# A change to a kernel

A Trainium2 kernel in raw Bass. Each change is traced through the code before it is run; then its result is given, and at the end why.

## The inputs

From the reference program:

~~~python
D_MODEL = 1024
BATCH = 1
SEQ = 512
DEPTH = 1
CHUNK = 64
D_MIX = D_MODEL
HEAD_DIM = 64
ATT_WIDTH = 3 * D_MIX // 8
ATT_HEADS = ATT_WIDTH // HEAD_DIM
ATT_PAST_CHUNKS = 8
ATT_BAND = (ATT_PAST_CHUNKS + 1) * CHUNK
REL_CLIP = 128
ML_WIDTH = 3 * D_MIX // 8
ML_HEADS = ML_WIDTH // HEAD_DIM
CONV_WIDTH = 4
GLA_WIDTH = D_MIX - ATT_WIDTH - ML_WIDTH
GLA_HEADS = 4
GLA_DV = GLA_WIDTH // GLA_HEADS
GLA_DK = GLA_DV // 2
GLA_KW = GLA_HEADS * GLA_DK
GLA_RANK = 16
GLA_TAU = 16.0
IN_SPLITS = (ATT_WIDTH, ATT_WIDTH, ATT_WIDTH, ATT_WIDTH,
             ML_WIDTH, ML_WIDTH, ML_WIDTH, ML_WIDTH, ML_HEADS, ML_HEADS, ML_WIDTH,
             GLA_KW, GLA_KW, GLA_WIDTH, GLA_RANK, GLA_WIDTH)
D_IN = sum(IN_SPLITS)
EPS = 1e-6
NEG = -1e30
MLA_HEADS = 8
QK_NOPE_DIM = 64
QK_ROPE_DIM = 32
QK_HEAD_DIM = QK_NOPE_DIM + QK_ROPE_DIM
V_HEAD_DIM = 64
Q_LORA_RANK = 256
KV_LORA_RANK = 128
ROPE_THETA = 10000.0
Q_BLOCK = 128
MLA_OUT = MLA_HEADS * V_HEAD_DIM
RWKV_HEADS = 8
def setup_inputs(seed=0):
    out = dict(first_inputs(seed))
    for name, value in second_inputs(seed + 1).items():
        if name != "x":
            out[name + "_2"] = value
    return out
def setup_inputs(seed=0):
    import zlib
    import numpy as np
    out = dict(_drawn_inputs(seed))
    spreads = {}
    factors = {'b_alpha': 2.772,
     'rel_bias': 7.004,
     'q_norm_g_2': 3.966,
     'kv_norm_g_2': 3.301,
     'mla_out_g_2': 4.472,
     'rwkv_w2_2': 8.0,
     'rwkv_a0_2': 4.002,
     'rwkv_a2_2': 4.034,
     'rwkv_k_k_2': 8.0,
     'rwkv_k_a_2': 5.991,
     'rwkv_gn_g_2': 6.605,
     'rwkv_gn_b_2': 7.302,
     'router_b_2': 3.964,
     'exp_b1_2': 8.0,
     'exp_b2_2': 6.427,
     'ln2_g_2': 2.809,
     'ln2_b_2': 2.863}
    for name, (base, spread) in spreads.items():
        noise = np.random.default_rng([zlib.crc32(name.encode()), seed]).standard_normal(out[name].shape)
        drawn = base * np.exp(spread * noise) if base else spread * noise
        out[name] = __import__('jax').numpy.asarray(drawn.astype(out[name].dtype))
    for name, factor in factors.items():
        out[name] = (out[name] * factor).astype(out[name].dtype)
    return out
~~~

## The kernel

This version passes the check below. Parts that the changes do not touch are left out, as marked.

~~~python
import math
from contextlib import ExitStack
import concourse.bass as bass
import concourse.mybir as mybir
import numpy as np
ALU = mybir.AluOpType
ACT = mybir.ActivationFunctionType
AX = mybir.AxisListType
F32 = mybir.dt.float32
BF16 = mybir.dt.bfloat16
F32R = mybir.dt.float32r
I32 = mybir.dt.int32
U32 = mybir.dt.uint32
P = 128
SEQ = 512
D = 1024
TT = SEQ // P
DT = D // P
NEG = -1e30
CHUNK = 64
HD = 64
# ... lines 22 to 30 left out
GDK = 32
# ... lines 32 to 34 left out
RMS_EPS = 1e-6
QL, KVL, ROPE, NOPE, VD = 256, 128, 32, 64, 64
QK = NOPE + ROPE
NH = 8
MLA_IN = QL + KVL + ROPE
RW = 512
RH = 8
# ... lines 42 to 47 left out
E = 32
# ... lines 49 to 53 left out
CAP = 128
# ... lines 55 to 63 left out
        self.sem = nc.alloc_semaphore(name=name)
# ... lines 65 to 72 left out
        self.sem = nc.alloc_semaphore(name=name)
# ... lines 74 to 82 left out
        self.banks = ctx.enter_context(nc.psum_tensor("banks", [P, NBANK, 512], F32))
        self.far = ExitStack()
        self.x = ctx.enter_context(nc.sbuf_tensor("x_tokens", [P, TT, D], F32))
        self.ident = ctx.enter_context(nc.sbuf_tensor("ident", [P, P], F32))
# ... lines 87 to 148 left out
        for place, piece in (beside[who] if beside else ()):
# ... lines 150 to 279 left out
def mixers(c, A, mod, b1_parts, unused_rows, y, vec, rows_in):
# ... lines 281 to 283 left out
    def own(name, step=1):
        signals.append(Signal(nc, "mix_" + name, step))
        return signals[-1]
# ... lines 287 to 335 left out
    squares, roots, inverses, normed = (own("sums_of_squares"), own("roots"), own("inverse_roots"),
                                        own("rows_normalised"))
# ... lines 338 to 354 left out
    gates_made, gated = own("gates_made"), own("gated")
    w_in, c_in, c_ready, half_added, summed = ([own(f"ada_{i}_in", 16) for i in range(2)], own("c_in", 16), own("silu_c"), own("ada_added"),
                                               own("ada_summed"))
    half_scaled = own("ada_scaled")
    row_in, row_done, row_stored = [own(f"ada_b_{i}_in", 16) for i in range(2)], own("mod_rows_done"), own("mod_stored", 16)
    with ExitStack() as ctx:
        def sb(name, shape, dt=F32):
            return ctx.enter_context(nc.sbuf_tensor(name, shape, dt))
# ... lines 363 to 395 left out
        g_col, stat = sb("norm_col", [P, DT]), sb("mix_stat", [P, 2, TT])
# ... lines 397 to 405 left out
        by_head = lambda v, heads: v.rearrange("p t (h d) -> p t h d", h=heads)
# ... lines 407 to 410 left out
        rows = lambda h: slice(h * GDK, (h + 1) * GDK)
# ... lines 412 to 892 left out
                def gate_rows():
                    dve.wait_ge(c.bias_stored.sem, 16)
                    dve.wait_ge(g_turned.sem, 1)
                    v.tensor_scalar(gi, c.banks[0:H, 5, :], bias_if[:, 0:1], None, ALU.add)
                    c.dve(dve, v.tensor_scalar(gf, c.banks[0:H, 6, :], bias_if[:, 1:2], None, ALU.add))
# ... lines 898 to 1112 left out
def joined(c, name, weights, h, vec, before, after, done_with):
# ... lines 1114 to 1116 left out
    def own(signal, step=1):
        signals.append(Signal(nc, name + "_" + signal, step))
        return signals[-1]
# ... lines 1120 to 1125 left out
    products, taken, weighted, squared = own("products"), own("products_taken"), own("rows_weighted"), own("rows_squared")
    variances, roots, made = own("variances"), own("roots"), own("h_made")
# ... lines 1128 to 1137 left out
    with ExitStack() as ctx:
        def sb(what, shape, dt=F32):
            return ctx.enter_context(nc.sbuf_tensor(name + "_" + what, shape, dt))
# ... lines 1141 to 1146 left out
        junk = spare
        with nc.Block(name) as block:
# ... lines 1149 to 1179 left out
                        sp.dma_start(after["rows"][:, t, :], h[:, t, :]).then_inc(c.rows_stored.sem, 16)
                        if t >= 1:
                            sp.wait_ge(kept.sem, t)
                            sp.dma_start(after["sums"][:, t - 1, :], c.x[:, t - 1, :]).then_inc(c.sums_stored.sem, 16)
                    sp.wait_ge(kept.sem, TT)
                    sp.dma_start(after["sums"][:, TT - 1, :], c.x[:, TT - 1, :]).then_inc(c.sums_stored.sem, 16)
# ... lines 1186 to 1281 left out
                def root(t):
                    act.wait_ge(variances.sem, t + 1)
                    nc.scalar.activation(s_col[:, t:t + 1], s_col[:, t:t + 1], ACT.Sqrt).then_inc(roots.sem, 1)
# ... lines 1285 to 1311 left out
            def _(dve):
# ... lines 1313 to 1331 left out
                def take(t, n):
                    cols = half(n)
                    if entering and n == 0:
                        dve.wait_ge(x_in[t].sem, 16)
                    dve.wait_ge(products.sem, 2 * t + n + 1)
                    bank = c.banks[:, 2 * (t % 2) + n, :]
                    if entering:
                        v.tensor_tensor(c.x[:, t, cols], c.x[:, t, cols], bank, ALU.add).then_inc(taken.sem, 1)
                        dve.wait_ge(taken.sem, 2 * t + n + 1)
                        v.tensor_tensor(h[:, t, cols], c.x[:, t, cols], front[:, cols], ALU.mult).then_inc(weighted.sem, 1)
                    else:
                        v.tensor_tensor(h[:, t, cols], bank, front[:, cols], ALU.mult).then_inc(taken.sem, 1)
                        dve.wait_ge(taken.sem, 2 * t + n + 1)
                        v.scalar_tensor_tensor(out=c.x[:, t, cols], in0=c.x[:, t, cols], scalar=ALPHA, in1=h[:, t, cols],
                                               op0=ALU.mult, op1=ALU.add).then_inc(weighted.sem, 1)
                    dve.wait_ge(weighted.sem, 2 * t + n + 1)
                    return v.bn_stats(stats[:, t, n, :], wide[:, t, cols])
# ... lines 1349 to 1358 left out
                def low_h(t):
                    for b in range(2):
                        dve.wait_ge(h_hi.sem, 2 * t + b + 1)
                        rows = slice(4 * b, 4 * b + 4)
                        v.tensor_tensor(after["hT"][:, 1, rows, tile(t)], fours(c.banks[:, 4 + b, :]),
                                        after["hT"][:, 0, rows, tile(t)], ALU.subtract).then_inc(h_lo.sem, 1)
# ... lines 1365 to 1370 left out
                def make_h(t):
                    dve.wait_ge(roots.sem, t + 1)
# ... lines 1373 to 1377 left out
                def keep_x(t):
# ... lines 1379 to 1382 left out
                    scaled(c.x, wide, t, slice(0, D), shift).then_inc(kept.sem, 1)
# ... lines 1384 to 1405 left out
def hybrid_then_moe(nc, A, out):
    with ExitStack() as ctx:
        c = Core(nc, ctx)
        sums = nc.dram_tensor("token_sums", [SEQ + CAP, D], F32).ap()
# ... lines 1410 to 1428 left out
        small = rwkv_small(nc, raw_free)
        with ExitStack() as heads:
            qT = heads.enter_context(nc.sbuf_tensor("mla_qT", [QK, NH, SEQ], F32))
            kT = heads.enter_context(nc.sbuf_tensor("mla_kT", [QK, NH, SEQ], F32))
# ... lines 1433 to 1451 left out
def second_projection(c, A, hT, lat, raw, qT, kT, v_tok, flat, small, later, done_with):
    nc = c.nc
    signals = []
    def own(signal, step=1):
        signals.append(Signal(nc, "second_" + signal, step))
        return signals[-1]
# ... lines 1458 to 1468 left out
    sums, roots, normed = own("latent_sums"), own("latent_roots"), own("latents_normed")
# ... lines 1470 to 1483 left out
    for _, _, who, _ in uses:
# ... lines 1485 to 1491 left out
    SCALE = QK ** -0.5
    half = ROPE // 2
    with ExitStack() as ctx:
        def sb(what, shape, dt=F32):
            return ctx.enter_context(nc.sbuf_tensor("second_" + what, shape, dt))
# ... lines 1497 to 1499 left out
        gcol, stat = sb("latent_g", [P, 3]), sb("latent_stat", [P, 2, 2, TT])
# ... lines 1501 to 1507 left out
        more = sb("key_squares", [P, 2, SEQ])
        squared = [spread_out[:, i].rearrange("p t s -> p (t s)") for i in range(2)] + [more[:, i, :] for i in range(2)]
        norm, ones_of = small["norm"][:], small["ones_of"][:]
        junk = turned_q[:].rearrange("p a s -> p (a s)").rearrange("p (t n) -> p t n", t=TT)
# ... lines 1512 to 1514 left out
        with nc.Block("second_projection") as block:
            @block.sync
            def _(sp):
# ... lines 1518 to 1528 left out
                for k in range(2):
                    sp.dma_start(uq_nope[:, k, :].rearrange("p (h d) -> p h d", h=NH), uq_dram[:, k, :, 0:NOPE]).then_inc(up_in.sem, 16)
# ... lines 1531 to 1534 left out
            def _(pool):
# ... lines 1536 to 1543 left out
                for place, source in later:
                    pool.dma_start(place, source, **slow).then_inc(c.loaded.sem, 16)
# ... lines 1546 to 1550 left out
            def _(pe):
# ... lines 1552 to 1567 left out
                def give(u):
# ... lines 1569 to 1595 left out
                    elif what in ("turn_a", "turn_b"):
                        pe.wait_ge(arranged.sem, 1)
                        for k in range(2):
                            cols = swapped[:, k, int(what == "turn_b"), 4 * i:4 * i + 4].rearrange("p h e j -> p (h e j)")
# ... lines 1600 to 1625 left out
            def _(act):
# ... lines 1627 to 1638 left out
                def previous(i, b):
                    f = feature[i]
                    act.wait_ge(products.sem, i + 1)
                    nc.scalar.activation(p[:, f, 1:SEQ], c.banks[:, b, 0:SEQ - 1], ACT.Copy,
                                         scale=mu[:, f:f + 1]).then_inc(mixed_in.sem, 1)
# ... lines 1644 to 1646 left out
                def square(f):
# ... lines 1648 to 1650 left out
                    nc.scalar.activation(squared[f], p[:, RP + f, :], ACT.Square,
                                         scale=small["cols"][:, 2, f:f + 1]).then_inc(squares.sem, 1)
                def arrange():
                    act.wait_ge(up_in.sem, 16 * 6)
                    for k in range(2):
                        for kind in range(2):
                            for e in range(2):
                                src = uq_rope[:, k, :, (e + kind) % 2:ROPE:2]
                                last = nc.scalar.activation(swapped[:, k, kind, :, e, :], src, ACT.Copy,
                                                            scale=-SCALE if kind == 1 and e == 0 else SCALE)
                    last.then_inc(arranged.sem, 1)
                def take(u):
                    what, i, _, _ = uses[u]
                    bank = bank_of(u)
                    act.wait_ge(stream.sem, u + 1)
                    if what == "latent":
                        if u == 0:
                            act.wait_ge(gain_in.sem, 32)
                        last = nc.scalar.activation(latT[:, i, :], bank, ACT.Copy, scale=gcol[:, i:i + 1])
                    elif what == "value":
                        last = nc.scalar.activation(v_tok[:, i, :], bank, ACT.Copy)
                    elif what in ("sine", "cosine"):
                        last = nc.scalar.activation(table[:, int(what == "cosine"), :], bank, ACT.Copy)
                    elif what == "norm":
                        nc.scalar.activation(norm.rearrange("p t h -> p (t h)"), bank[:, 0:TT * RH], ACT.Sqrt)
                        last = nc.scalar.activation(p[:, 3 * RP + 1, :], p[:, 3 * RP + 1, :], ACT.Sigmoid)
                    elif what == "key_turn":
                        for h in range(NH):
                            last = nc.scalar.activation(kT[NOPE:QK, h, :], bank[0:ROPE, :], ACT.Copy)
                    else:
                        dst = kT if what == "key" else qT
                        for j in range(2):
                            last = nc.scalar.activation(dst[0:NOPE, 2 * i + j, :], bank[j * NOPE:(j + 1) * NOPE, :], ACT.Copy,
                                                        scale=1.0 if what == "key" else SCALE)
                    last.then_inc(by_act.sem, 1)
                act.wait_ge(sums.sem, 1)
                nc.scalar.activation(stat[:, 1], stat[:, 0], ACT.Sqrt).then_inc(roots.sem, 1)
# ... lines 1688 to 1712 left out
            def _(dve):
# ... lines 1714 to 1758 left out
                def take(u):
                    what, i, _, _ = uses[u]
                    bank = bank_of(u)
                    dve.wait_ge(stream.sem, u + 1)
                    if what == "latent":
                        dve.wait_ge(gain_in.sem, 32)
                        v.tensor_scalar(latT[:, i, :], bank, gcol[:, i:i + 1], None, ALU.mult).then_inc(by_dve.sem, 1)
                    elif what == "value":
                        v.tensor_copy(v_tok[:, i, :], bank).then_inc(by_dve.sem, 1)
                    elif what == "turn_a":
                        if i == 0:
                            dve.wait_ge(by_act.sem, count["act"][sine_at + 2])
                        v.tensor_tensor(turned_q[:, 0, :], bank, table[:, 1, :], ALU.mult).then_inc(by_dve.sem, 1)
                    elif what == "turn_b":
                        v.tensor_tensor(turned_q[:, 1, :], bank, table[:, 0, :], ALU.mult).then_inc(by_dve.sem, 1)
                        dve.wait_ge(by_dve.sem, count["dve"][u + 1])
                        for g in range(4):
                            rows = slice(32 * g, 32 * g + 32)
                            last = v.tensor_tensor(qT[NOPE:QK, 4 * i + g, :], turned_q[rows, 0, :], turned_q[rows, 1, :], ALU.add)
                        c.dve(dve, last)
                    else:
                        dst = kT if what == "key" else qT
                        for j in range(2):
                            src = bank[j * NOPE:(j + 1) * NOPE, :]
                            if what == "key":
                                last = v.tensor_copy(dst[0:NOPE, 2 * i + j, :], src)
                            else:
                                last = v.tensor_scalar(dst[0:NOPE, 2 * i + j, :], src, SCALE, None, ALU.mult)
                        last.then_inc(by_dve.sem, 1)
# ... lines 1788 to 1790 left out
                for t in range(TT):
                    last = v.tensor_tensor_reduce(out=table[:, 0, tile(t)], in0=lat[:, t, QL:QL + KVL], in1=lat[:, t, QL:QL + KVL],
                                                  scale=1.0, scalar=0.0, op0=ALU.mult, op1=ALU.add,
                                                  accum_out=stat[:, 0, 1, t:t + 1])
                c.dve(dve, last)
                v.tensor_scalar(stat[:, 0, 0, :], stat[:, 0, 0, :], 1.0 / QL, RMS_EPS, ALU.mult, ALU.add)
                v.tensor_scalar(stat[:, 0, 1, :], stat[:, 0, 1, :], 1.0 / KVL, RMS_EPS, ALU.mult, ALU.add).then_inc(sums.sem, 1)
                dve.wait_ge(roots.sem, 1)
# ... lines 1799 to 1827 left out
def rwkv_small(nc, ctx):
    def sb(name, shape):
        return ctx.enter_context(nc.sbuf_tensor(name, shape, F32))
    return dict(into=sb("rwkv_into", [P, RP, TT]), outof=sb("rwkv_outof", [P, RP, TT]), bonus=sb("rwkv_bonus", [P, TT, RH]),
                bd=sb("pair_blocks", [P, P]), g2=sb("rwkv_g2", [P, RW]), cols=sb("rwkv_cols", [P, 6, RP]),
                wa2=sb("lora_w", [P, RW]), ones_of=sb("pair_select", [P, 2]), norm=sb("kk_norms", [P, TT, RH]), out_g=sb("mla_out_gain", [P, NH * VD]), stat=sb("lat_stat", [P, 2, TT]))
SMALL_LOADS = 9
IDLE_PRODUCTS = 2
def rwkv_small_loads(A, small):
    flat = lambda name: A[name].rearrange("a n -> (a n)")
    cols, wa2 = small["cols"], small["wa2"]
# ... lines 1839 to 1849 left out
    return dict(ar=w(RP, TT, 2, P), bT=w(RP, SEQ), kT=w(RP, SEQ), inverse=w(TT, RH, P))
def attend_and_prepare(c, raw, qT, kT, v_tok, mix, small, kept, done_with):
    nc = c.nc
    signals = []
    def own(name, step=1):
        signals.append(Signal(nc, "prepare_" + name, step))
        return signals[-1]
# ... lines 1857 to 1861 left out
    into, outof, bonus, bd, wa2, stat, ones_of, norm = (small[name][:] for name in (
# ... lines 1863 to 1867 left out
    select = ar_flat[0:RH, RP * SEQ:RP * SEQ + RW].rearrange("p (f s) -> p f s", f=RP)
    inv_rows = ar_flat[0:RH, RP * SEQ + RW:RP * SEQ + RW + SEQ]
    key_mix, bonus_in = halves(spare, 0), halves(spare, 1)
    junk = lambda t: spare[:, t * NH * VD:(t + 1) * NH * VD]
    order = tuple(range(TT))
    units = [(h, t) for t in order for h in range(NH)]
    n = len(units)
    tile = lambda t: slice(t * P, (t + 1) * P)
# ... lines 1876 to 1882 left out
    e_in, ar_in, F_in = own("before_factors"), own("up_to_factors"), own("inverse_factors")
# ... lines 1884 to 1890 stand in the diff
        room = Carve(sb("prepare_room", [P, 4 * RP * SEQ], side="right")[:])
# ... lines 1892 to 1895 left out
        with nc.Block("attend_and_prepare") as block:
            @block.gpsimd
            def _(pool):
# ... lines 1899 to 1908 left out
                g.affine_select(out=flat_select, in_=flat_select, compare_op=ALU.is_ge, fill=0.0, base=63,
                                pattern=[[-1, RW]], channel_multiplier=64).then_inc(selected.sem, 1)
# ... lines 1911 to 1931 left out
            def _(pe):
# ... lines 1933 to 1946 left out
                def out(i):
# ... lines 1948 to 1950 left out
                    if h == 0 and g >= 2:
                        pe.wait_ge(taken.sem, g - 1)
# ... lines 1953 to 1955 left out
                    last.then_inc(out_ready.sem, 1)
# ... lines 1957 to 1991 left out
                for i in range(2, n + 3):
                    if i in (6, 7):
                        spread_inverses(i - 4)
                    elif i < 10:
                        nc.tensor.matmul(c.banks[:, 5, 0:256], c.ident[:], v_tok[:, 0, 0:256], start=True, stop=True)
# ... lines 1997 to 2001 left out
                    if i - 2 < n:
# ... lines 2003 to 2008 stand in the diff
                    w = (units[i][1] + 1) * P
                    act.wait_ge(turned_p.sem, i + 1)
                    if i >= 2:
                        act.wait_ge(out_ready.sem, i - 1)
                    nc.scalar.activation(pT[:, i % 2, 0:w], c.banks[:, 2 + i % 2, 0:w], ACT.Copy).then_inc(copied_p.sem, 1)
                def exp(i):
                    w = (units[i][1] + 1) * P
                    act.wait_ge(masked.sem, i + 1)
                    nc.scalar.activation(s[:, i % 3, 0:w], s[:, i % 3, 0:w], ACT.Exp, scale=-1.0, bias=top[:, i:i + 1],
                                         accum_out=total[:, i:i + 1]).then_inc(probs.sem, 1)
                def growing(f):
# ... lines 2020 to 2022 left out
                    nc.scalar.activation(e[:, f, :], e[:, f, :], ACT.Exp, scale=DECAY).then_inc(e_in.sem, 1)
                    nc.scalar.activation(ar[:, f, :, 1, :], by_tile(F[:, f, :]), ACT.Exp, scale=DECAY).then_inc(ar_in.sem, 1)
                def shrinking(f):
                    act.wait_ge(ar_in.sem, f + 1)
                    nc.scalar.activation(F[:, f, :], F[:, f, :], ACT.Exp, scale=-DECAY).then_inc(F_in.sem, 1)
# ... lines 2028 to 2031 left out
                for i in range(n + 2):
# ... lines 2033 to 2039 left out
                        shrinking(i - 12)
# ... lines 2041 to 2048 stand in the diff
                def hide(i):
                    w = (units[i][1] + 1) * P
# ... lines 2051 to 2055 left out
                    v.tensor_tensor_reduce(out=s[:, i % 3, 0:w], in0=c.banks[:, i % 2, 0:w], in1=mask[:, SEQ - w:SEQ], scale=-1.0,
                                           scalar=3.0e38, op0=ALU.add, op1=ALU.min,
                                           accum_out=top[:, i:i + 1]).then_inc(masked.sem, 1)
                def take(g):
                    t = order[g]
                    of_tile = slice(g * NH, (g + 1) * NH)
                    dve.wait_ge(probs.sem, (g + 1) * NH)
                    c.dve(dve, v.reciprocal(rinv[:, of_tile], total[:, of_tile]))
                    dve.wait_ge(out_ready.sem, (g + 1) * NH)
                    place = mix[:, t, 0:NH * VD]
# ... lines 2066 to 2073 stand in the diff
                    for t in range(TT):
                        last = v.tensor_tensor_scan(F[:, f, tile(t)], c.ones[:], e[:, f, tile(t)], 0.0, ALU.mult, ALU.add)
# ... lines 2076 to 2081 left out
                def invert_norms():
                    c.dve(dve, v.tensor_scalar(norm, norm, 1e-12, None, ALU.max))
                    v.reciprocal(norm, norm).then_inc(inv_ready.sem, 1)
                def copy_inverses():
                    dve.wait_ge(inv_turned.sem, 1)
                    v.tensor_copy(inv_rows, c.banks[0:RH, 5, :]).then_inc(inv_copied.sem, 1)
# ... lines 2088 to 2116 left out
                for i in range(4, n):
# ... lines 2118 to 2126 left out
                    if i == 20:
                        dve.wait_ge(bonus_ready.sem, 1)
# ... lines 2129 to 2138 stand in the diff
    nc = c.nc
    p = raw[:].rearrange("p (f s) -> p f s", f=RWKV_IN // P)
    v, gate_in = p[:, 2 * RP:3 * RP, :], p[:, 3 * RP + 1, :]
    with ExitStack() as ctx:
        tok = ctx.enter_context(nc.sbuf_tensor("rwkv_tok", [P, 3, TT, RW], F32))
        v_tok, b_tok, k_tok = tok[:, 0], tok[:, 1], tok[:, 2]
        free = Carve(raw[:, 0:3 * RP * SEQ])
        o_tok = free(TT, RW)
# ... lines 2147 to 2153 stand in the diff
    nc = c.nc
    signals = []
    def own(name, step=1):
        signals.append(Signal(nc, "rwkv_" + name, step))
        return signals[-1]
    nt = work(TT, RH, P)
    X0 = work(TT, RH, P)
    bc_mat = work(TT, RH, P)
    staged = free(2, RH, P)
    kv_mat = Carve(X0.rearrange("p t h s -> p (t h s)"))(2, 2, 4, P)
    scale = Carve(staged.rearrange("p a h s -> p (a h s)"))
    scale_next, rhs = scale(TT - 1, RP, P), scale(RW)
    state = free(TT - 1, RP, P)
    B, S = 4, 32
# ... lines 2168 to 2172 left out
    blocks_out, blocks_in = [own(f"blocks_of_tile_{t}_out", 16) for t in range(TT)], own("blocks_in", 16)
    cleared, x_cleared = own("block_inverse_cleared"), own("inverses_cleared")
# ... lines 2175 to 2180 stand in the diff
    scales, rhs_ready, rhs_added, u_ready, u_copied = (own("scales_ready"), own("rhs_ready"), own("rhs_added"), own("u_ready"),
                                                       own("u_copied"))
    s_ready, carried, o_ready, o_added = own("s_ready"), own("carried"), own("o_ready"), own("o_added")
    gains_in, g_ready, g_taken, g_scaled = own("norm_rows_in", 16), own("gates_ready"), own("gates_taken"), own("gates_scaled")
    variances, roots, gated = own("head_variances"), own("head_roots"), own("rows_gated")
    scale_row = bT.rearrange("p f s -> p (f s)").rearrange("p (t n) -> p t n", t=TT)
    shift_row = kT.rearrange("p f s -> p (f s)").rearrange("p (t n) -> p t n", t=TT)
# ... lines 2188 to 2193 stand in the diff
    with ExitStack() as ctx:
        NB = ctx.enter_context(nc.sbuf_tensor("block_rows", [P, S, S], F32))
        XTB = ctx.enter_context(nc.sbuf_tensor("block_inverse_T", [P, S, S], F32))
# ... lines 2197 to 2200 left out
        gains = gate["places"]
        s_head, r_head = ctx.enter_context(nc.sbuf_tensor("head_sums", [P, TT, RH], F32)), ctx.enter_context(
            nc.sbuf_tensor("head_roots", [P, TT, RH], F32))
        y = NB[:].rearrange("p a b -> p (a b)").rearrange("p (r h s) -> p r h s", r=2, h=4)
        u = XTB[:].rearrange("p a b -> p (a b)").rearrange("p (r n) -> p r n", r=2)
        with nc.Block("rwkv_core") as block:
            @block.sync
            def _(sp):
                for i, row in enumerate(gate["gains"]):
                    sp.dma_start(gains[i], row).then_inc(gains_in.sem, 16)
                for t in range(TT):
                    sp.wait_ge(b_raw.sem, 2 * t + 2)
                    for b in range(B):
                        rows = slice(S * b, S * b + S)
                        sp.dma_start(from_blocks[S * b + RH * t:S * b + RH * (t + 1), :].rearrange("h (i c) -> i h c", i=S),
                                     staged[rows, t % 2, :, rows]).then_inc(blocks_out[t].sem, 16)
# ... lines 2217 to 2223 left out
                for t in range(TT):
                    for b in range(B):
                        rows = slice(S * b, S * b + S)
                        sp.dma_start(inverse[rows, t, :, rows], to_rows[S * b + RH * t:S * b + RH * (t + 1), :].rearrange(
                            "h (i c) -> i h c", i=S)).then_inc(inv_in[t].sem, 16)
            @block.gpsimd
            def _(pool):
# ... lines 2231 to 2234 left out
                c.pool(pool, nc.gpsimd.memset(XTB[:], 0.0))
                nc.gpsimd.memset(XTB[:].rearrange("p a b -> p (a b)")[:, 0:S * S:S + 1], 1.0).then_inc(cleared.sem, 1)
# ... lines 2237 to 2246 stand in the diff
                    c.pool(pool, nc.gpsimd.tensor_tensor(scale_next[:, t], bd[:].unsqueeze(1).broadcast_to([P, RP, P]),
                                                         along(outof, t), ALU.mult))
                    nc.gpsimd.tensor_tensor(scale_next[:, t], scale_next[:, t], along(into, t + 1), ALU.mult).then_inc(scales.sem, 1)
                pool.wait_ge(gains_in.sem, 32)
                for t in range(TT):
                    pool.wait_ge(g_taken.sem, t + 1)
                    c.pool(pool, nc.gpsimd.tensor_tensor(by_head(shift_row[:, t]), by_head(v_tok[:, t]),
                                                         gate["bonus"][:, t, :].unsqueeze(2).broadcast_to([P, RH, 64]), ALU.mult))
# ... lines 2255 to 2260 stand in the diff
                    t, q = step_of(i)
                    s = slice(t * P, (t + 1) * P)
# ... lines 2263 to 2269 left out
                def turn_rows(n):
# ... lines 2271 to 2275 left out
                    for f in range(RP):
                        last = nc.tensor.transpose(c.banks[:, 6 + n % 2, f * P:(f + 1) * P], source[:, f, t * P:(t + 1) * P], c.ident[:])
                    last.then_inc(rows_turned.sem, 1)
                for i in range(units + 2):
# ... lines 2280 to 2294 left out
                    if i >= 2:
# ... lines 2296 to 2302 left out
                        for h, f, j, n in heads_of(q):
                            v = v_tok[:, t, h * 64:(h + 1) * 64]
                            nc.tensor.matmul(c.banks[:, 6, h * 64:(h + 1) * 64], kv_mat[:, g % 2, 0, n, :], v, start=True, stop=True)
                            last = nc.tensor.matmul(c.banks[:, 7, h * 64:(h + 1) * 64], kv_mat[:, g % 2, 1, n, :], v,
                                                    start=True, stop=True)
# ... lines 2308 to 2325 stand in the diff
                                     stop=True).then_inc(g_ready.sem, 1)
                pe.wait_ge(mv_copied.sem, TT)
                for i in range(-2, units + 5):
                    if i + 2 < units:
# ... lines 2330 to 2334 left out
                        for h, f, j, n in heads_of(q):
                            last = nc.tensor.transpose(c.banks[:, 6 + i % 2, n * P:(n + 1) * P], inverse[:, g, h, :], c.ident[:])
# ... lines 2337 to 2396 left out
                    if i >= 6 and i % 2 == 0 and (i - 6) // 2 < TT - 1:
# ... lines 2398 to 2401 left out
                        for f in range(RP):
                            out, s = c.banks[:, 6, f * P:(f + 1) * P], slice(f * P, (f + 1) * P)
                            nc.tensor.matmul(out, k_tok[:, t, s], v_tok[:, t, s], start=True, stop=False)
# ... lines 2405 to 2410 left out
            def _(act):
# ... lines 2412 to 2418 left out
                for n in range(3 * TT):
# ... lines 2420 to 2432 stand in the diff
                    act.wait_ge(g_ready.sem, t + 1)
                    nc.scalar.activation(scale_row[:, t, :], c.banks[:, t, :], ACT.Copy).then_inc(g_taken.sem, 1)
                for i in range(-2, units + 5):
                    if i + 2 < units:
                        g, q = step_of(i + 2)
                        act.wait_ge(x0_turned.sem, i + 3)
                        nc.scalar.activation(X0[:, g, 4 * q:4 * q + 4, :], flat_heads(c.banks[:, 6 + i % 2, :]), ACT.Copy).then_inc(x0_copied.sem, 1)
# ... lines 2440 to 2457 left out
                    if i >= 5 and i % 2 == 1 and t < TT:
                        act.wait_ge(u_ready.sem, t + 1)
                        if t >= 2:
                            act.wait_ge(o_ready.sem, t - 1)
                        nc.scalar.activation(u[:, t % 2, :], c.banks[:, 5, :], ACT.Copy).then_inc(u_copied.sem, 1)
# ... lines 2463 to 2471 stand in the diff
                    dve.wait_ge(b_raw.sem, i + 1)
# ... lines 2473 to 2487 left out
                for i in range(S - 1):
                    n, m = i + 1, S - 1 - i
                    product = tmp[:, 0:n * m].rearrange("p (a b) -> p a b", a=n)
                    place = XTB[:, 0:n, i + 1:S]
                    c.dve(dve, nc.vector.tensor_tensor(product, NB[:, i, i + 1:S].unsqueeze(1).broadcast_to([P, n, m]),
                                                       XTB[:, 0:n, i].unsqueeze(2).broadcast_to([P, n, m]), ALU.mult))
                    last = nc.vector.tensor_tensor(place, place, product, ALU.add)
                    if i < S - 2:
                        c.dve(dve, last)
                    else:
# ... lines 2498 to 2520 stand in the diff
                    if i >= 7 and i % 2 == 1 and t < TT:
# ... lines 2522 to 2524 left out
                        nc.vector.tensor_tensor(rhs, c.banks[:, 5, :], m0v[:, t, :], ALU.add).then_inc(rhs_added.sem, 1)
                        if t >= 2:
                            dve.wait_ge(o_added.sem, t - 1)
                            spread_of(t - 2)
                    if 1 <= i <= units:
# ... lines 2530 to 2534 left out
                        nc.vector.tensor_tensor(xa[0:64, (i - 1) % 2], flat_heads(c.banks[0:64, 2, 0:256]),
                                                X0[0:64, g, 4 * q:4 * q + 4, 0:64], ALU.add)
# ... lines 2537 to 2553 left out
                    if i >= 10 and i % 2 == 0:
                        gate_rows((i - 10) // 2)
# ... lines 2556 to 2570 stand in the diff
    nc = c.nc
    with ExitStack() as ctx:
# ... lines 2573 to 2580 left out
        done_with = joined(c, "leave", A["w_o_2"].rearrange("a k n -> (a k) n"), h, vec,
               dict(rows=(part(2), part(4), part(3), A["ln1_g_2"].rearrange("a n -> (a n)"),
                          A["ln1_b_2"].rearrange("a n -> (a n)")), final=final_rows),
               dict(kind="logits", hT=hT, router=rw, rows=h_rows[0:SEQ, :].rearrange("(t p) d -> p t d", p=P),
                    sums=sums[0:SEQ, :].rearrange("(t p) d -> p t d", p=P),
# ... lines 2586 to 2589 left out
def load_expert_chunk(c, A, engine, e, ch, place=None):
# ... lines 2591 to 2598 left out
def experts(c, A, h, h_rows, bias_rows, sums, gates, slots, plan, vec, out, gates_T, bias2, rb, done_with):
    nc = c.nc
    HALF = FF // 2
    with ExitStack() as ctx:
        def sb(name, shape, dt=F32):
            return ctx.enter_context(nc.sbuf_tensor(name, shape, dt))
# ... lines 2605 to 2633 left out
        own = lambda name, step=1: Signal(nc, name, step)
# ... lines 2635 to 2660 left out
        last_y, tile_sums, totals, roots, finished = (own("last_y_copied"), own("tile_sums"), own("tile_totals"), own("roots"),
# ... lines 2662 to 2675 left out
        with nc.Block("experts") as block:
            @block.sync
            def _(sp):
# ... lines 2679 to 2730 left out
                for t in range(TT):
                    sp.dma_start(c.x[:, t, :], sums[t * P:(t + 1) * P, :]).then_inc(came[t].sem, 16)
# ... lines 2733 to 2783 left out
            def _(pe):
# ... lines 2785 to 2788 left out
                def bias():
                    for g in range(4):
                        rows = slice(32 * g, 32 * g + 3)
# ... lines 2792 to 2832 left out
                def count_members():
                    pe.wait_ge(members.sem, 1)
                    rows = member[:].rearrange("p t e -> p (t e)")
# ... lines 2836 to 2850 left out
                def turn_gates():
                    pe.wait_ge(gates_ready.sem, 1)
                    nc.tensor.transpose(c.banks[:, 7, 0:P], dense[:].rearrange("p t e -> p (t e)"), c.ident[:]).then_inc(gates_turned.sem, 1)
# ... lines 2854 to 2858 left out
                def bias_2(tiles):
                    for n in range(2):
                        for t in tiles:
                            rows = slice(E * t, E * t + E)
# ... lines 2863 to 2898 left out
            def _(dve):
# ... lines 2900 to 2935 left out
                def route():
# ... lines 2937 to 2952 left out
                    v.tensor_reduce(member[:, 0:TT, :], hot.rearrange("p t k e -> p t e k"), AX.X, ALU.add).then_inc(members.sem, 1)
                def weigh():
# ... lines 2955 to 2961 left out
                    v.tensor_reduce(dense[:], gated_hot.rearrange("p t k e -> p t e k"), AX.X, ALU.add).then_inc(gates_ready.sem, 1)
# ... lines 2963 to 3078 left out
                def finish_rows(t):
                    dve.wait_ge(roots.sem, t + 1)
# ... lines 3081 to 3083 left out
                def last(i):
# ... lines 3085 to 3091 left out
                    for n in range(2):
                        cols = slice(n * 512, (n + 1) * 512)
                        v.tensor_tensor(ysb[:, cols], y_bank[:, cols], vec[:, 2, cols], ALU.mult).then_inc(last_y.sem, 1)
# ... lines 3095 to 3202 left out
~~~

## The check

Each version is built for the chip and then run in the instruction-level simulator with its race detector on. The run must end, and the outputs must be finite and agree with the reference within bounds. A version can fail by a data race, a semaphore race, a deadlock, NaN or inf, wrong values, a read of memory that it has not written, or a refusal by the build. The simulator fills memory that was never written with NaN and refuses most reads of bytes that still belong to an earlier tile.

## Change 1, to the kernel above

~~~diff
--- before.py
+++ after.py
@@ -1884,7 +1884,7 @@
     bonus_products, bonus_ready, ka_ready = own("bonus_products"), own("bonus_ready"), own("kk_by_rate")
     scored, masked, probs, turned_p, copied_p = (own("scores"), own("masked"), own("probabilities"), own("probabilities_turned"),
                                                  own("probabilities_copied"))
-    out_ready, taken, summed, rooted = own("heads_out"), own("tile_taken"), own("latent_sums"), own("latent_roots")
+    out_ready, taken = own("heads_out"), own("tile_taken")
     with ExitStack() as ctx:
         def sb(name, shape, **at):
             return ctx.enter_context(nc.sbuf_tensor(name, shape, F32, **at))
@@ -2003,6 +2003,8 @@
                         turn(i - 2)
                     if i >= 3:
                         out(i - 3)
+                for _ in range(IDLE_PRODUCTS):
+                    nc.tensor.matmul(c.banks[:, 0, :], c.ident[:], v_tok[:, 0, :], start=True, stop=True)
             @block.scalar
             def _(act):
                 def copy(i):
@@ -2041,8 +2043,6 @@
                     if i == 16:
                         nc.scalar.activation(into, into, ACT.Exp, scale=DECAY)
                         nc.scalar.activation(outof, outof, ACT.Exp, scale=DECAY)
-                act.wait_ge(summed.sem, 1)
-                nc.scalar.activation(stat[:, 1, :], stat[:, 0, :], ACT.Sqrt).then_inc(rooted.sem, 1)
             @block.vector
             def _(dve):
                 v = nc.vector
@@ -2066,8 +2066,10 @@
                     v.tensor_tensor(place.rearrange("p (h d) -> p h d", h=NH),
                                     c.banks[:, 4 + g % 2, :].rearrange("p (h d) -> p h d", h=NH),
                                     rinv[:, of_tile].unsqueeze(2).broadcast_to([P, NH, VD]), ALU.mult).then_inc(taken.sem, 1)
+                    if g == TT - 1:
+                        return
                     dve.wait_ge(taken.sem, g + 1)
-                    return v.tensor_tensor_reduce(out=junk(t), in0=place, in1=place, scale=1.0, scalar=0.0, op0=ALU.mult,
+                    v.tensor_tensor_reduce(out=junk(t), in0=place, in1=place, scale=1.0, scalar=0.0, op0=ALU.mult,
                                                   op1=ALU.add, accum_out=stat[:, 0, t:t + 1])
                 def cumulate(f):
                     dve.wait_ge(decays_in.sem, f + 1)
@@ -2129,10 +2131,7 @@
                         v.tensor_copy(bonus.rearrange("p t h -> p (t h)"), c.banks[:, 6, 0:TT * RH])
                     if i >= 11 and i % NH == 3:
                         take(i // NH - 1)
-                c.dve(dve, take(TT - 1))
-                v.tensor_scalar(stat[:, 0, :], stat[:, 0, :], 1.0 / (NH * VD), RMS_EPS, ALU.mult, ALU.add).then_inc(summed.sem, 1)
-                dve.wait_ge(rooted.sem, 1)
-                v.reciprocal(stat[:, 1, :], stat[:, 1, :])
+                take(TT - 1)
     c.loaded.passed(SMALL_LOADS)
     return [signal.sem for signal in signals]
 def rwkv(c, A, raw, mix, small, kept, flat):
@@ -2147,7 +2146,8 @@
         rows = lambda name: over_partitions(A[name].rearrange("a n -> (a n)"), RW)
         gate = dict(inputs=gate_in, weights=small["g2"], bonus=small["bonus"], gains=(rows("rwkv_gn_g_2"), rows("rwkv_gn_b_2")),
                     places=(small["wa2"][:], p[:, 3 * RP, :]))
-        latent = dict(rows=lambda t: mix[:, t, 0:NH * VD], roots=small["stat"][:, 1, :], gains=small["out_g"][:])
+        latent = dict(rows=lambda t: mix[:, t, 0:NH * VD], sums=small["stat"][:, 0, :], roots=small["stat"][:, 1, :],
+                      gains=small["out_g"][:])
         return rwkv_core(c, kept["ar"], kept["bT"], kept["kT"], v, kept["inverse"], v_tok, b_tok, k_tok, small["into"], small["outof"],
                          small["bd"], mix[:, :, D - RW:D], o_tok, free, Carve(flat), gate, latent)
 def rwkv_core(c, ar, bT, kT, vT, inverse, v_tok, b_tok, k_tok, into, outof, bd, o_part, m0v, free, work, gate, latent):
@@ -2175,6 +2175,7 @@
     solved, x0_turned, x0_copied = own("blocks_solved"), own("x0_turned"), own("x0_copied")
     inv_out, inv_in = own("block_inverses_out", 16), [own(f"block_inverses_of_tile_{t}_in", 16) for t in range(TT)]
     rows_turned, rows_copied = own("token_rows_turned"), own("token_rows_copied")
+    latent_sums, latent_roots, latent_ready = own("latent_sums"), own("latent_roots"), own("latent_ready")
     k_ready, k_masked, mv_done, mv_copied = own("k_products_ready"), own("k_products_masked"), own("mv_done"), own("mv_copied")
     y_ready, y_copied, x_ready, x_taken = own("y_ready"), own("y_copied"), own("x_ready"), own("x_taken")
     z_ready, z_copied, j_ready, j_copied = own("z_ready"), own("z_copied"), own("join_ready"), own("join_copied")
@@ -2188,6 +2189,7 @@
     by_head = lambda x: x.rearrange("p (h d) -> p h d", h=RH)
     heads_of = lambda q: [(4 * q + n, 2 * q + n // 2, n % 2, n) for n in range(4)]
     rows_of = lambda j: slice(64 * j, 64 * j + 64)
+    out_bank = lambda t: c.banks[:, (7, 1)[t % 2], :]
     four = lambda m: m.unsqueeze(1).unsqueeze(1).broadcast_to([P, 2, 2, P])
     by_pair = lambda x: x.rearrange("p (m j) s -> p m j s", m=2)
     flat_heads = lambda bank: bank.rearrange("p (h s) -> p h s", h=4)
@@ -2237,10 +2239,6 @@
                 nc.gpsimd.memset(inverse, 0.0)
                 nc.gpsimd.memset(z, 0.0)
                 nc.gpsimd.memset(xa, 0.0).then_inc(x_cleared.sem, 1)
-                for t in range(TT):
-                    place, root = latent["rows"](t), latent["roots"][:, t:t + 1].broadcast_to([P, NH * VD])
-                    c.pool(pool, nc.gpsimd.tensor_tensor(place, place, root, ALU.mult))
-                    nc.gpsimd.tensor_tensor(place, place, latent["gains"], ALU.mult)
                 pool.wait_ge(solved.sem, 1)
                 for t in range(TT - 1):
                     along = lambda x, at: x[:, :, at:at + 1].broadcast_to([P, RP, P])
@@ -2255,6 +2253,11 @@
                     c.pool(pool, nc.gpsimd.tensor_tensor(shift_row[:, t], shift_row[:, t], gains[1], ALU.add))
                     c.pool(pool, nc.gpsimd.tensor_tensor(shift_row[:, t], shift_row[:, t], scale_row[:, t], ALU.mult))
                     nc.gpsimd.tensor_tensor(scale_row[:, t], scale_row[:, t], gains[0], ALU.mult).then_inc(g_scaled.sem, 1)
+                pool.wait_ge(latent_ready.sem, 1)
+                for t in range(TT):
+                    place, root = latent["rows"](t), latent["roots"][:, t:t + 1].broadcast_to([P, NH * VD])
+                    c.pool(pool, nc.gpsimd.tensor_tensor(place, place, root, ALU.mult))
+                    nc.gpsimd.tensor_tensor(place, place, latent["gains"], ALU.mult)
             @block.tensor
             def _(pe):
                 for i in range(units):
@@ -2308,18 +2311,21 @@
                         last.then_inc(mv_done.sem, 1)
                 cur = lambda t, f: state[:, t - 1, f, :]
                 def outputs(t):
-                    if t >= 1:
-                        pe.wait_ge(o_added.sem, t)
+                    if t >= 2:
+                        pe.wait_ge(o_added.sem, t - 1)
                     pe.wait_ge(u_copied.sem, t + 1)
                     for f in range(RP):
                         for j in range(2):
                             h = 2 * f + j
-                            out = c.banks[:, 7, h * 64:(h + 1) * 64]
+                            out = out_bank(t)[:, h * 64:(h + 1) * 64]
                             if t >= 1:
                                 nc.tensor.matmul(out, ar[:, f, t, 1, :], cur(t, f)[:, j * 64:(j + 1) * 64], start=True, stop=False)
                             last = nc.tensor.matmul(out, bc_mat[:, t, h, :], u[:, t % 2, h * 64:(h + 1) * 64], start=(t == 0),
                                                     stop=True)
-                    last.then_inc(o_ready.sem, 1)
+                        if t == TT - 1 and f % 2 == 1:
+                            last.then_inc(o_ready.sem, 1)
+                    if t < TT - 1:
+                        last.then_inc(o_ready.sem, 1)
                 pe.wait_ge(solved.sem, 1)
                 for t in range(TT):
                     nc.tensor.matmul(c.banks[:, t, :], gate["inputs"][:, t * P:(t + 1) * P], gate["weights"][:], start=True,
@@ -2420,13 +2426,15 @@
                     dst, t = (v_tok, b_tok, k_tok)[n // TT], n % TT
                     act.wait_ge(rows_turned.sem, n + 1)
                     nc.scalar.activation(dst[:, t, :], c.banks[:, 6 + n % 2, :], ACT.Copy).then_inc(rows_copied.sem, 1)
+                act.wait_ge(latent_sums.sem, 1)
+                nc.scalar.activation(latent["roots"], latent["sums"], ACT.Sqrt).then_inc(latent_roots.sem, 1)
                 def mv(t):
                     act.wait_ge(mv_done.sem, 2 * t + 2)
                     nc.scalar.activation(m0v[:, t, :], c.banks[:, 6, :], ACT.Copy)
                     nc.scalar.activation(o_part[:, t, :], c.banks[:, 7, :], ACT.Copy).then_inc(mv_copied.sem, 1)
-                def root(t):
-                    act.wait_ge(variances.sem, t + 1)
-                    nc.scalar.activation(r_head[:, t, :], s_head[:, t, :], ACT.Sqrt).then_inc(roots.sem, 1)
+                def root(t, heads=slice(0, RH), more=0):
+                    act.wait_ge(variances.sem, t + 1 + more)
+                    nc.scalar.activation(r_head[:, t, heads], s_head[:, t, heads], ACT.Sqrt).then_inc(roots.sem, 1)
                 for t in range(TT):
                     mv(t)
                 for t in range(TT):
@@ -2463,9 +2471,16 @@
                         if t >= 2:
                             root(t - 2)
                 root(TT - 2)
-                root(TT - 1)
+                root(TT - 1, slice(0, RH // 2))
+                root(TT - 1, slice(RH // 2, RH), 1)
             @block.vector
             def _(dve):
+                last_rows = latent["rows"](TT - 1)
+                c.dve(dve, nc.vector.tensor_tensor_reduce(out=X0.rearrange("p t h s -> p (t h s)")[:, 0:NH * VD], in0=last_rows,
+                                                          in1=last_rows, scale=1.0, scalar=0.0, op0=ALU.mult, op1=ALU.add,
+                                                          accum_out=latent["sums"][:, TT - 1:TT]))
+                nc.vector.tensor_scalar(latent["sums"], latent["sums"], 1.0 / (NH * VD), RMS_EPS, ALU.mult,
+                                        ALU.add).then_inc(latent_sums.sem, 1)
                 dve.wait_ge(c.masks.sem, c.masks.at(1))
                 for i in range(units):
                     t, q = step_of(i)
@@ -2498,23 +2513,34 @@
                         last.then_inc(solved.sem, 1)
                     if i % 3 == 2 and i < 18:
                         mask(2 + i // 3)
-                def spread_of(t):
-                    o, square = by_head(m0v[:, t, :]), X0[:, t].rearrange("p h s -> p (h s)")[:, 0:RW]
-                    sums = s_head[:, t, :]
+                    if i == 20:
+                        dve.wait_ge(latent_roots.sem, 1)
+                        nc.vector.reciprocal(latent["roots"], latent["roots"]).then_inc(latent_ready.sem, 1)
+                def part_of(k):
+                    heads = slice(0, RH) if k is None else slice(k * RH // 2, (k + 1) * RH // 2)
+                    return heads, slice(heads.start * 64, heads.stop * 64)
+                def spread_of(t, k=None):
+                    heads, cols = part_of(k)
+                    own_rows = m0v[:, t, cols]
+                    o = own_rows.rearrange("p (h d) -> p h d", d=64)
+                    square = X0[:, t].rearrange("p h s -> p (h s)")[:, cols]
+                    sums = s_head[:, t, heads]
                     c.dve(dve, nc.vector.tensor_reduce(sums, o, AX.X, ALU.add))
-                    c.dve(dve, nc.vector.scalar_tensor_tensor(out=o, in0=sums.unsqueeze(2).broadcast_to([P, RH, 64]),
+                    c.dve(dve, nc.vector.scalar_tensor_tensor(out=o, in0=sums.unsqueeze(2).broadcast_to([P, heads.stop - heads.start, 64]),
                                                               scalar=-1.0 / 64, in1=o, op0=ALU.mult, op1=ALU.add))
-                    c.dve(dve, nc.vector.tensor_tensor(square, m0v[:, t, :], m0v[:, t, :], ALU.mult))
-                    c.dve(dve, nc.vector.tensor_reduce(sums, by_head(square), AX.X, ALU.add))
+                    c.dve(dve, nc.vector.tensor_tensor(square, own_rows, own_rows, ALU.mult))
+                    c.dve(dve, nc.vector.tensor_reduce(sums, square.rearrange("p (h d) -> p h d", d=64), AX.X, ALU.add))
                     nc.vector.tensor_scalar(sums, sums, 1.0 / 64, GN_EPS, ALU.mult, ALU.add).then_inc(variances.sem, 1)
-                def gate_rows(t):
-                    dve.wait_ge(roots.sem, t + 1)
-                    o, place = by_head(m0v[:, t, :]), o_part[:, t, :]
-                    c.dve(dve, nc.vector.reciprocal(r_head[:, t, :], r_head[:, t, :]))
-                    c.dve(dve, nc.vector.tensor_tensor(o, o, r_head[:, t, :].unsqueeze(2).broadcast_to([P, RH, 64]), ALU.mult))
+                def gate_rows(t, k=None):
+                    heads, cols = part_of(k)
+                    dve.wait_ge(roots.sem, t + 1 + (k or 0))
+                    own_rows, place, root = m0v[:, t, cols], o_part[:, t, cols], r_head[:, t, heads]
+                    o = own_rows.rearrange("p (h d) -> p h d", d=64)
+                    c.dve(dve, nc.vector.reciprocal(root, root))
+                    c.dve(dve, nc.vector.tensor_tensor(o, o, root.unsqueeze(2).broadcast_to([P, heads.stop - heads.start, 64]), ALU.mult))
                     dve.wait_ge(g_scaled.sem, t + 1)
-                    c.dve(dve, nc.vector.tensor_tensor(place, m0v[:, t, :], scale_row[:, t, :], ALU.mult))
-                    nc.vector.tensor_tensor(place, place, shift_row[:, t, :], ALU.add).then_inc(gated.sem, 1)
+                    c.dve(dve, nc.vector.tensor_tensor(place, own_rows, scale_row[:, t, cols], ALU.mult))
+                    nc.vector.tensor_tensor(place, place, shift_row[:, t, cols], ALU.add).then_inc(gated.sem, 1)
                 dve.wait_ge(x_cleared.sem, 1)
                 for i in range(units + 5):
                     t = (i - 5) // 2
@@ -2556,15 +2582,17 @@
                     if i >= 8 and i % 2 == 0:
                         t = (i - 8) // 2
                         dve.wait_ge(o_ready.sem, t + 1)
-                        nc.vector.tensor_tensor(m0v[:, t, :], o_part[:, t, :], c.banks[:, 7, :], ALU.add).then_inc(o_added.sem, 1)
+                        nc.vector.tensor_tensor(m0v[:, t, :], o_part[:, t, :], out_bank(t), ALU.add).then_inc(o_added.sem, 1)
                 dve.wait_ge(o_added.sem, TT - 1)
                 spread_of(TT - 2)
                 gate_rows(TT - 2)
-                dve.wait_ge(o_ready.sem, TT)
-                nc.vector.tensor_tensor(m0v[:, TT - 1, :], o_part[:, TT - 1, :], c.banks[:, 7, :], ALU.add).then_inc(o_added.sem, 1)
-                dve.wait_ge(o_added.sem, TT)
-                spread_of(TT - 1)
-                gate_rows(TT - 1)
+                for k in range(2):
+                    dve.wait_ge(o_ready.sem, TT + k)
+                    cols = slice(k * RW // 2, (k + 1) * RW // 2)
+                    c.dve(dve, nc.vector.tensor_tensor(m0v[:, TT - 1, cols], o_part[:, TT - 1, cols], out_bank(TT - 1)[:, cols], ALU.add))
+                    spread_of(TT - 1, k)
+                for k in range(2):
+                    gate_rows(TT - 1, k)
         c.masks.passed(1)
     return [s.sem for s in signals]
 def mixed(c, A, h, h_rows, sums, part, final, bias2, rb, done_with):
~~~

### Trace

1. The hunks in order.
- 1884: drops the signals `summed` and `rooted`.
- 2003: PE gains `IDLE_PRODUCTS` = 2 matmuls into bank 0, `[128, 512]`, from `c.ident` and `v_tok[:, 0, :]`, after the loop.
- 2043: ACT loses its wait on `summed` and the Sqrt of `stat`.
- 2066: `take(3)` returns before its sum of squares; the others still write `stat[:, 0, t]`.
- 2131: DVE loses the scale, the wait on `rooted` and the reciprocal.
- 2146, 2175, 2189: `latent["sums"]` = `stat[:, 0, :]`; signals `latent_sums`, `latent_roots`, `latent_ready`; `out_bank(t)` is bank 7 for even t, bank 1 for odd t.
- 2239, 2253: the Pool scaling of `mix` moves to the end, behind `latent_ready`.
- 2311: `outputs(t)` waits `o_added >= t-1`, writes `out_bank(t)`; tile 3 increments `o_ready` at f = 1 and f = 3.
- 2426, 2471: ACT Sqrt behind `latent_sums`; `root` for tile 3 is split in two.
- 2478: DVE sum of squares of tile 3, junk into `X0[0:512]`, then scale.
- 2513: reciprocal at i == 20; `spread_of` and `gate_rows` take halves.
- 2582: the adds read `out_bank(t)`; tile 3 is added in two halves.

2. Idle matmuls in bank 0. Bank `i % 2` is read by `hide(i)`. The last even unit is 30, and n = 32. PE's `turn(31)` consumes probabilities of unit 31, and `exp(31)` waits `masked >= 32`. DVE is a strict FIFO queue, so `hide(30)` precedes `hide(31)`. The body of `turn` is left out. If it waits on `probs`, bank 0 is free when the idle matmuls issue. Each is 512 fp32 columns, one bank, with start=True: legal. Nothing printed reads the result.

3. Removed waits in `attend_and_prepare`. The sums for t = 0..2 are written in that block and read in the next block, `rwkv_core`. `take(3)` writes `mix[:, 3, 0:512]` last, and the new reduce reads it in the next block. The old Pool code also read `mix` and `stat[:, 1]` across this boundary with no wait of its own, so the ordering rests on the end of the block, whose code is left out. No use of `summed` or `rooted` remains in the printed lines.

4. The latent chain. DVE reduce writes `sums[:, 3]`, `c.dve` waits for it, and `tensor_scalar` scales all 4 columns and sets `latent_sums` = 1. ACT waits for 1 after the 12 row copies, writes `roots`, and sets `latent_roots` = 1. DVE at i = 20 of `range(31)` waits for 1, inverts, and sets `latent_ready` = 1. Pool waits for it last. Is there a cycle? ACT's 12 copies need PE's `turn_rows`, in the PE loop of the k products, ahead of `pe.wait_ge(solved.sem, 1)`. That loop needs DVE masks `mask(2 + i // 3)` at i = 2, 5, ..., 17, all before i = 20. No printed wait makes ACT's copies depend on `solved`, so the chain can finish. `stat[:, 1]` is written by the Sqrt before its first read.

5. The junk write into `X0[:, 0:512]`. `kv_mat` is carved from `X0`, and `mask` writes it later on DVE, after the `c.dve` wait on the reduce. ACT writes `X0` only after `x0_turned`, much later and through `solved`. This is ordered.

6. Pool's moved scaling touches `mix[:, t, 0:512]`; `o_part` is `mix[:, :, 512:1024]`, disjoint. The DVE reduce read of tile 3 precedes `latent_ready` through the chain in step 4, so the read comes before the scaling. Values are as before.

7. `o_ready` counts. RP = 4, since h = 2f + j covers 8 heads. Tiles 0, 1, 2 give 1, 2, 3. Tile 3 gives 4 after f = 1 (heads 0..3, columns 0:256) and 5 after f = 3 (columns 256:512). DVE waits `TT + k` = 4, then 5. ACT's `o_ready >= t - 1` covers only values 1 and 2. `variances`: tiles 0..2 give 3, halves give 4 and 5; `root(3, 0:4)` waits 4 and `root(3, 4:8, 1)` waits 5. `roots` reaches 4 and 5; `gate_rows(3, k)` waits 4 + k. The counts agree. `gated` ends at 5 rather than 4; no wait on it is printed.

8. Reuse of the output banks. `outputs(2)` writes bank 7 after `o_added >= 1`, the add of tile 0 that read bank 7. `outputs(3)` writes bank 1 after `o_added >= 2`, the add of tile 1. Between these tiles the reuse holds. `o_added` now ends at 3; the printed waits reach at most `TT - 1` = 3.

9. Other users of banks 1 and 7 in PE's last loop. The x0 transposes write `c.banks[:, 6 + i % 2]`, so bank 7 was already shared. Bank 1 held gate products for t = 1, read by ACT under `g_taken`. Bank 2 serves the `xa` add, 5 serves rhs and u, 6 the states. The y, z and join products need banks too, and their lines (2337 to 2396) are left out, so whether bank 1 is in use when `outputs(1)` runs cannot be settled here.

10. The split of tile 3: does DVE read bank 1 while PE still writes it? At `o_ready` = 4, DVE issues `tensor_tensor(m0v[:, 3, 0:256], o_part[:, 3, 0:256], out_bank(3)[:, 0:256])`. PE goes straight on to f = 2 and f = 3, four matmuls each, into `out_bank(3)[:, 256:512]`, with no wait inside the f loop. Both touch bank 1 on all 128 partitions. The Trainium skill, "PSUM — Partial Sum Buffer", states that two engines on the same bank and quadrant collide even on disjoint columns, and that guarding goes by bank and quadrant, not by address. No semaphore orders the DVE read against these eight matmuls: DVE waits only for 4, and PE waits for nothing from DVE after `o_added >= 2` and `u_copied >= 4`. These accesses are unordered on every schedule. In time they may not overlap, since DVE first runs `spread_of(2)` and `gate_rows(2)`, but the printed code provides no ordering edge.

11. A second effect of the same lines: the matmuls for f = 2, 3 use start=True, which by the same page clears the written-bits of the whole bank but not its data. Each head's pair (start, then accumulate) completes before the next head starts, so the sums stay right and columns 0:256 keep their values.

12. Legality. New DVE instructions have at most one PSUM input. Slices of heads 0:4 and 4:8 give `[128, 4, 64]` views with matching broadcasts. Pool touches only SBUF. No new SBUF or PSUM space is allocated; three semaphores are added and two removed.

13. Weighing. The latent chain, the counts and the values close. The unordered access of step 10, DVE reading bank 1 while PE writes its other half, follows from the printed lines alone and counts as a PSUM bank conflict. A clash on bank 1 with left-out users (step 9) would be of the same kind and come earlier. A pass needs the detector to judge by bytes or by actual overlap in time. The forecast is a data race on bank 1.

Verdict before the run: it fails with a data race (chance of passing: 30 in 100).

### Result

The version failed with a data race.

~~~text
PsumBankConflict: PSUM bank conflict (core 0): DVE READ(banks) and the earlier PE WRITE(banks) both use PSUM bank 1, partitions 0-31, and nothing orders them: the earlier instruction is PE instruction #2636 and engine DVE is only synchronized with PE instructions through #2628.
Prior Instruction I-6392 :  PE Matmult out=[dt.float32@banks_set+960:[[4096, 128], [1, 64]]] in=[dt.float32@block_inverse_T_set+960:[[1024, 128], [1, 64]], dt.float32@rwkv_room_set+12160:[[12288, 128], [1, 128]]] start_tensor_calc=False stop_tensor_calc=True tile_size=(128, 128) tile_position=(0, 0)  update:S[rwkv_o_ready]++1
Current Instruction I-6871 : DVE TensorTensor wait:S[rwkv_o_ready]>=4 out=[dt.float32@rwkv_raw_set+1536:[[7168, 128], [1, 256]]] in=[dt.float32@h_mix_set+3584:[[4096, 128], [1, 256]], dt.float32@banks_set+512:[[4096, 128], [1, 256]]] op=AluOpType.add  update:S[dve_chain]++1
~~~

## Trying a fix

Step 10 found it. PE #2636, I-6392, is head 7 of tile 3 at `banks` offset 960, eight matmuls past #2628, which raises `o_ready` to 4. I-6871 reads offset 512, 256 columns, on that count alone. The second half needs another bank, freed by tile 2's add.

~~~diff
--- before.py
+++ after.py
@@ -2190,5 +2190,5 @@
     heads_of = lambda q: [(4 * q + n, 2 * q + n // 2, n % 2, n) for n in range(4)]
     rows_of = lambda j: slice(64 * j, 64 * j + 64)
-    out_bank = lambda t: c.banks[:, (7, 1)[t % 2], :]
+    out_bank = lambda t, k=0: c.banks[:, (7, 1)[(t + k) % 2], :]
     four = lambda m: m.unsqueeze(1).unsqueeze(1).broadcast_to([P, 2, 2, P])
     by_pair = lambda x: x.rearrange("p (m j) s -> p m j s", m=2)
@@ -2316,7 +2316,10 @@
                     pe.wait_ge(u_copied.sem, t + 1)
                     for f in range(RP):
+                        k = int(t == TT - 1 and f >= RP // 2)
+                        if k == 1 and f == RP // 2:
+                            pe.wait_ge(o_added.sem, t)
                         for j in range(2):
                             h = 2 * f + j
-                            out = out_bank(t)[:, h * 64:(h + 1) * 64]
+                            out = out_bank(t, k)[:, h * 64:(h + 1) * 64]
                             if t >= 1:
                                 nc.tensor.matmul(out, ar[:, f, t, 1, :], cur(t, f)[:, j * 64:(j + 1) * 64], start=True, stop=False)
@@ -2590,5 +2593,5 @@
                     dve.wait_ge(o_ready.sem, TT + k)
                     cols = slice(k * RW // 2, (k + 1) * RW // 2)
-                    c.dve(dve, nc.vector.tensor_tensor(m0v[:, TT - 1, cols], o_part[:, TT - 1, cols], out_bank(TT - 1)[:, cols], ALU.add))
+                    c.dve(dve, nc.vector.tensor_tensor(m0v[:, TT - 1, cols], o_part[:, TT - 1, cols], out_bank(TT - 1, k)[:, cols], ALU.add))
                     spread_of(TT - 1, k)
                 for k in range(2):
~~~

Heads 0 to 3 of tile 3 stay in bank 1, and heads 4 to 7 go to bank 7 after `o_added` reaches 3, the add of tile 2 at i = 12. That add needs only `o_ready` 3, and the kernel before the change waited for the same count even earlier, so no deadlock is expected. Counts and columns stay. The remaining risk is a fault hidden behind this one, in the split tail, Pool's late scaling or left-out bank users. Chance of passing: 88 in 100.

The patched version passed the check.

The run confirms that the patched version passes; it was not run on a chip. The patch cures the fault: the two halves of tile 3 are in different banks. It gives up a possible overlap, since the products of heads 4 to 7 now wait for tile 2's add. "That add needs only `o_ready` 3" is too narrow: at i = 12, `gate_rows(1)` stands ahead of the add in DVE's queue and waits for `roots` and `g_scaled`.

## Why change 1 failed

The rule comes from the Trainium skill, "PSUM — Partial Sum Buffer": two engines on one bank and quadrant collide even on disjoint columns. The kernel before the change was protected by one increment after the whole f loop, awaited as `o_ready >= TT` before the read of bank 7.

On a chip, an overlap in time would raise `PSUM_COLLISION` and corrupt reads; whether it overlaps is not run.

The trace in hindsight. The forecast of change 1 was right. Step 10 decided it, with the right bank, semaphore value and pair. Of the two PE waits named there, `o_added >= 2` is raised by DVE and `u_copied >= 4` by ACT; neither orders the later matmuls against DVE's read. Steps 2, 3, 4, 5 and 9 rested on left-out lines; in step 5 that is the body of `mask`. The patched version keeps the idle matmuls into bank 0, the latent chain and bank 1 for tile 1 and heads 0..3 of tile 3, so the simulator's check found no fault in any of them; this settles nothing about the chip. The possible second clash in step 9 did not appear.

To carry over. When a change adds an earlier semaphore increment so that a reader can start on part of a matmul result, check every later matmul that writes the same PSUM bank and quadrant: it must wait for the reader's access to finish, or the reader must wait for it. Disjoint columns do not separate them.
